# A change to a kernel

A Trainium2 kernel in Tile. Each change is traced through the code before it is run; then its result is given, and at the end why.

## The inputs

From the reference program:

~~~python
D_MODEL = 2048
BATCH = 1
SEQ = 256
DEPTH = 2
N_A_LAYERS = DEPTH // 2
N_B_LAYERS = DEPTH - N_A_LAYERS
RMS_EPS = 1e-6
ROPE_BASE = 10000.0
RET_HEADS = 8
RET_QK_DIM = D_MODEL // RET_HEADS
RET_V_DIM = 2 * D_MODEL // RET_HEADS
RET_CHUNK = 128
MLA_HEADS = D_MODEL // 128
MLA_NOPE_DIM = 128
MLA_ROPE_DIM = 64
MLA_V_DIM = 128
MLA_KV_RANK = 512
MLA_Q_RANK = 3 * MLA_KV_RANK
ATTN_BLOCK = 128
D_FF = 4 * D_MODEL
kernel_name = "yoco_retention_mla_hybrid"
_drawn_inputs = setup_inputs
def setup_inputs(seed: int = 0) -> dict:
    key = jax.random.key(seed)
    ks = jax.random.split(key, 24)
    f32 = jnp.float32
    out_gain = (2.0 * DEPTH) ** -0.5
    def w(k, shape, fan_in, gain=1.0):
        return jax.random.normal(k, shape, f32) * (gain * fan_in ** -0.5)
    def g(k, shape):
        return 1.0 + 0.02 * jax.random.normal(k, shape, f32)
    nA, nB = N_A_LAYERS, N_B_LAYERS
    ret_in_width = 2 * RET_HEADS * RET_QK_DIM + 2 * RET_HEADS * RET_V_DIM
    x = jax.random.normal(ks[0], (BATCH, SEQ, D_MODEL), f32)
    offset = jax.random.randint(ks[1], (BATCH, 1), 0, 1024, dtype=jnp.int32)
    positions = offset + jnp.arange(SEQ, dtype=jnp.int32)[None, :]
    return {
        "x": x,
        "positions": positions,
        "norm_mix": g(ks[2], (DEPTH, D_MODEL)),
        "norm_mlp": g(ks[3], (DEPTH, D_MODEL)),
        "ret_w_in": w(ks[4], (nA, D_MODEL, ret_in_width), D_MODEL),
        "ret_w_out": w(ks[5], (nA, RET_HEADS * RET_V_DIM, D_MODEL), RET_HEADS * RET_V_DIM, out_gain),
        "kv_norm_in": g(ks[6], (D_MODEL,)),
        "mla_w_kv_down": w(ks[7], (D_MODEL, MLA_KV_RANK + MLA_ROPE_DIM), D_MODEL),
        "mla_kv_norm": g(ks[8], (MLA_KV_RANK,)),
        "mla_w_kv_up": w(ks[9], (MLA_KV_RANK, MLA_HEADS * (MLA_NOPE_DIM + MLA_V_DIM)), MLA_KV_RANK),
        "mla_k_nope_norm": g(ks[10], (MLA_NOPE_DIM,)),
        "mla_k_pe_norm": g(ks[11], (MLA_ROPE_DIM,)),
        "mla_w_dq": w(ks[12], (nB, D_MODEL, MLA_Q_RANK), D_MODEL),
        "mla_q_norm": g(ks[13], (nB, MLA_Q_RANK)),
        "mla_w_uq": w(ks[14], (nB, MLA_Q_RANK, MLA_HEADS * (MLA_NOPE_DIM + MLA_ROPE_DIM)), MLA_Q_RANK),
        "mla_q_nope_norm": g(ks[15], (nB, MLA_NOPE_DIM)),
        "mla_q_pe_norm": g(ks[16], (nB, MLA_ROPE_DIM)),
        "mla_w_o": w(ks[17], (nB, MLA_HEADS * MLA_V_DIM, D_MODEL), MLA_HEADS * MLA_V_DIM, out_gain),
        "mlp_w1": w(ks[18], (DEPTH, D_MODEL, D_FF), D_MODEL),
        "mlp_w2": w(ks[19], (DEPTH, D_FF, D_MODEL), D_FF, out_gain),
    }
def setup_inputs(seed=0):
    import zlib
    import numpy as np
    out = dict(_drawn_inputs(seed))
    spreads = {}
    factors = {'norm_mix': 4.4,
     'norm_mlp': 3.551,
     'kv_norm_in': 8.0,
     'mla_kv_norm': 8.0,
     'mla_k_nope_norm': 8.0,
     'mla_k_pe_norm': 8.0,
     'mla_q_norm': 8.0,
     'mla_q_nope_norm': 8.0,
     'mla_q_pe_norm': 8.0}
    for name, (base, spread) in spreads.items():
        noise = np.random.default_rng([zlib.crc32(name.encode()), seed]).standard_normal(out[name].shape)
        drawn = base * np.exp(spread * noise) if base else spread * noise
        out[name] = jnp.asarray(drawn.astype(out[name].dtype))
    for name, factor in factors.items():
        out[name] = (out[name] * factor).astype(out[name].dtype)
    return out
~~~

## The kernel

This version passes the check below. Parts that the changes do not touch are left out, as marked.

~~~python
import itertools
import math
from contextlib import ExitStack
import numpy as np
import concourse.bass as bass
import concourse.tile as tile
from concourse import mybir
from concourse._compat import with_exitstack
F32 = mybir.dt.float32
F32R = mybir.dt.float32r
BF16 = mybir.dt.bfloat16
I32 = mybir.dt.int32
AF = mybir.ActivationFunctionType
ALU = mybir.AluOpType
AX = mybir.AxisListType
PSUM = bass.MemoryType.PSUM
P = 128
NT = 2
S = NT * P
D = 2048
KD = D // P
NB = 4
EPS = 1e-6
RH, RDK, RDV = 8, 256, 512
NOPE, ROPE, MV, KVR, QR = 128, 64, 128, 512, 1536
KV_NBS, Q_NB = (320, 256), 384
GROUPS = (4, 4, 4, 4)
SEVEN = (3, 5, 7)
PI = math.pi
G_MIX0, G_MLP0, G_KV, G_MIX1, G_MLP1 = 0, 16, 32, 48, 64
G_CKV, G_CQ, G_KN, G_QN, G_ALL = 80, 84, 96, 97, 98
C_INVR, C_INVM, C_MASK, C_ID, C_ALL = 0, 128, 160, 544, 672
MAGIC = 1.5 * 2.0**23
MAGIC_HI = 1.5 * 2.0**35
def _pi_parts():
    two_pi = 2 * PI
    c1 = round(two_pi * 2**9) / 2**9
    c2 = round((two_pi - c1) * 2**23) / 2**23
    return c1, c2, two_pi - c1 - c2
@with_exitstack
def yoco(ctx: ExitStack, tc: tile.TileContext, a):
    nc = tc.nc
    pool = ctx.enter_context(tc.tile_pool(name="sb", bufs=1))
    psum = ctx.enter_context(tc.tile_pool(name="ps", bufs=1, space=PSUM))
    def f2k(shape, name, dtype=F32):
        return pool.tile([P, *shape], dtype, tag="f2k", bufs=14, name=name)
    def small(w, name):
        return pool.tile([P, w], F32, tag="small", bufs=36, name=name)
    def shaped(t, shape):
        v = t[:, : math.prod(shape)]
        return v.rearrange("p (a b) -> p a b", a=shape[0]) if len(shape) == 2 else v
    def bank(tag, shape, name):
        t = psum.tile([P, 512], F32, tag=tag, bufs=4 if tag == "acc" else 2, name=name)
        return shaped(t, shape)
    def two_banks(name):
        return psum.tile([P, 2, 512], F32, tag="at", bufs=1, name=name)
    def act_tile(name, dtype=F32R):
        return pool.tile([P, 2, 2, S], dtype, tag="act", bufs=24, name=name)
    queue = []
    clock, count = [0], itertools.count()
    def later(n, fn):
        queue.append((clock[0] + n, next(count), fn))
    def run_first():
        i = min(range(len(queue)), key=lambda i: queue[i][:2])
        due, _, fn = queue.pop(i)
        fn()
    def tick():
        clock[0] += 1
        while queue and min(q[0] for q in queue) <= clock[0]:
            run_first()
    def need(items, n):
        while len(items) < n:
            run_first()
    gains = pool.tile([P, G_ALL], F32, name="gains")
    cst = pool.tile([P, C_ALL], F32, name="cst")
    pos_i = pool.tile([P, NT], I32, name="pos_i")
    gpe = pool.tile([P, 2 * ROPE], F32, name="gpe")
    nc.scalar.dma_start(gains, a["gains"])
    ident = cst[:, C_ID : C_ID + P]
    mask = cst[:, C_MASK : C_MASK + 3 * P]
    neg_half = pool.tile([P, 16], F32, name="neg_half")
    nc.gpsimd.memset(neg_half, -0.5)
    warm = small(1, "warm")
    nc.scalar.copy(warm, neg_half[:, 0:1])
    nc.gpsimd.dma_start(pos_i, a["pos"])
    nc.gpsimd.dma_start(cst[:, :C_MASK], a["cst"][:, :C_MASK])
    dram = ctx.enter_context(tc.tile_pool(name="dr", bufs=1, space=bass.MemoryType.DRAM))
    x_home = [[dram.tile([P, 512], F32, name=f"xh_{t}_{b}") for b in range(NB)] for t in range(NT)]
    x = [[None] * NB for t in range(NT)]
    def x_tiles(home, name, apart=0):
        def bring(b):
            both = act_tile(f"x_{name}{b}", F32)
            for t in range(NT):
                x[t][b] = both[:, t].rearrange("p i s -> p (i s)")
                nc.gpsimd.dma_start(x[t][b], home(t, b))
        for b in range(NB):
            if apart:
                later(b * apart, lambda b=b: bring(b))
            else:
                bring(b)
    def gain(col):
        return gains[:, col : col + 1]
    def rstd(total, n, w, name):
        m = small(w, f"{name}_m")
        nc.gpsimd.tensor_scalar(m, total, 1.0 / n, EPS, op0=ALU.mult, op1=ALU.add)
        r = small(w, f"{name}_r")
        nc.gpsimd.tensor_tensor(r, m, neg_half[:, :w], op=ALU.pow)
        return r
    def rstds(total, sizes, name):
        w = total.free_size()
        m, r = small(w, f"{name}_m"), small(w, f"{name}_r")
        view = m.rearrange("p (t i h) -> p t i h", t=NT, i=len(sizes))
        for i, n in enumerate(sizes):
            nc.vector.tensor_scalar(view[:, :, i], total[:, :, i], 1.0 / n, EPS, op0=ALU.mult, op1=ALU.add)
        nc.gpsimd.tensor_tensor(r, m, neg_half[:, :w], op=ALU.pow)
        return r.rearrange("p (t i h) -> p t i h", t=NT, i=len(sizes))
    def square_sum(src, acc, name):
        junk = pool.tile([P, 512], BF16, tag="junk", bufs=2, name=f"{name}_sq")
        nc.scalar.activation(junk[:, : src.free_size()], src, AF.Square, accum_out=acc)
    def split(h, l, src, scale=None):
        if scale is None:
            nc.scalar.copy(h, src)
            nc.vector.tensor_tensor(l, src, h.bitcast(F32), op=ALU.subtract)
        else:
            nc.scalar.activation(h, src, AF.Copy, scale=scale)
            nc.vector.scalar_tensor_tensor(
                l, src, scale, h.bitcast(F32), op0=ALU.mult, op1=ALU.subtract
            )
    def split_act(v, src, scales=(None, None)):
        if scales == (None, None):
            split(v[:, :, 0], v[:, :, 1], src)
        else:
            for j in range(2):
                split(v[:, j, 0], v[:, j, 1], src[:, j], scales[j])
    def transposed(srcs, name):
        tp = bank("tp", [2, S], name)
        for j in range(2):
            for t in range(NT):
                nc.tensor.transpose(tp[:, j, t * P : (t + 1) * P], srcs(t, j), ident)
        return tp
    def stream(w, chunk, cols, name, use, done=None, before=None):
        raw = pool.tile([P, 2048], F32, tag="raw", bufs=3, name=f"{name}_raw")
# ... lines 143 to 145 left out
        for half in range(2):
            wh = pool.tile([P, 1024], F32R, tag="wh", bufs=5, name=f"{name}_wh{half}")
            wl = pool.tile([P, 1024], F32R, tag="wl", bufs=5, name=f"{name}_wl{half}")
# ... lines 149 to 164 left out
        tick()
    def piece(w, chunk, acc, act, g, nk, nb, name, before=None, done=None):
        if before is None:
            need(act, 2 * g + 2)
        def use(half, wh, wl):
            for j in range(2):
                k = g * 4 + half * 2 + j
# ... lines 172 to 180 left out
        )
    def gemm_t(w, chunk0, act, nk, name, done):
        acc = accs(512, name)
        n = nk // 8
        for g in range(n):
            need(act, 4 * g + 4)
            def use(half, wh, wl):
                for j in range(4):
                    k = g * 8 + half * 4 + j
                    a = act[k // 2][:, k % 2]
                    for f in range(2):
                        cols = slice(j * 256 + f * P, j * 256 + (f + 1) * P)
                        def low():
                            nc.tensor.matmul(acc[f][:, 0:S], wl[:, cols], a[:, 0], start=False, stop=False)
                        if k > 0:
                            low()
                        nc.tensor.matmul(
                            acc[f], wh[:, cols], a.rearrange("p i s -> p (i s)"), start=k == 0, stop=k == nk - 1
                        )
                        if k == 0:
                            low()
            stream(w, chunk0 + g, 2048, f"{name}{g}", use, (lambda: done(acc)) if g == n - 1 else None)
    def quad(w, chunk, x, mm, name):
        raw = pool.tile([P, 2048], F32, tag="raw", bufs=3, name=f"{name}_raw")
        nc.sync.dma_start(raw, w[chunk])
        v, more = x
        def a(t, k):
            return [v[:, k, i, t * P : (t + 1) * P] for i in range(2)]
        def s(n):
            return [more[:, n // 2, i, n % 2 * P : (n % 2 + 1) * P] for i in range(2)]
        def parts(src, n, part):
            wh = pool.tile([P, 1024], F32R, tag="wh", bufs=5, name=f"{name}_wh{part}")
            wl = pool.tile([P, 1024], F32R, tag="wl", bufs=5, name=f"{name}_wl{part}")
            split(wh[:, : n * 512], wl[:, : n * 512], src)
            return [[i[:, j * 512 : (j + 1) * 512] for i in (wh, wl)] for j in range(n)]
        if more is None:
            b11, b22 = parts(raw[:, 0:1024], 2, 0)
            mm("c11", a(0, 0), b11)
            mm("c21", a(1, 0), b11)
            mm("c12", a(0, 1), b22)
            mm("c22", a(1, 1), b22)
            b12, b21 = parts(raw[:, 1024:], 2, 1)
            mm("c12", a(0, 0), b12)
            mm("c22", a(1, 0), b12)
            mm("c11", a(0, 1), b21)
            mm("c21", a(1, 1), b21)
            return
        b11, b22 = parts(raw[:, 0:1024], 2, 0)
        u = [pool.tile([P, 2, 512], F32, tag="us", bufs=2, name=f"{name}_u{i}") for i in range(2)]
        nc.vector.tensor_tensor(
            u[0], raw[:, 0:1024].rearrange("p (i n) -> p i n", i=2),
            raw[:, 1024:1536].unsqueeze(1).to_broadcast([P, 2, 512]), op=ALU.add,
        )
        nc.vector.tensor_tensor(u[1][:, 0], u[0][:, 0], raw[:, 512:1024], op=ALU.add)
        nc.vector.tensor_tensor(u[1][:, 1], u[1][:, 0], raw[:, 1536:], op=ALU.add)
        mm("p1", a(0, 0), b11)
        mm("c12", s(3), b22)
        (b21,) = parts(raw[:, 1536:], 1, 1)
        mm("c11", a(0, 1), b21)
        u2, u4 = parts(u[1].rearrange("p i n -> p (i n)"), 2, 2)
        mm("c21", a(1, 1), u4)
        mm("p6", s(2), u2)
        u1, u3 = parts(u[0].rearrange("p i n -> p (i n)"), 2, 3)
        mm("p5", s(1), u1)
        mm("p7", s(0), u3)
    def gemm_pair(w, chunk0, act, kinds, name, done):
        made = {}
        total, count = {}, {}
        for seven in kinds:
            for key in ("c11", "c12", "c21"):
                total[key] = total.get(key, 0) + (1 if seven else 2)
            for key in ("p1", "p5", "p6", "p7") if seven else ("c22", "c22"):
                total[key] = total.get(key, 0) + 1
        def get(key):
            if key not in made:
                if key in ("p6", "p7"):
                    both = two_banks(f"{name}_p67")
                    made["p6"], made["p7"] = both[:, 0], both[:, 1]
                else:
                    made[key] = bank("tp" if key[0] == "p" else "acc", [512], f"{name}_{key}")
            return made[key]
        def mm(key, lhs, rhs):
            dst, n = get(key), count.get(key, 0)
            count[key] = n + 1
            (ah, al), (bh, bl) = lhs, rhs
            nc.tensor.matmul(dst, ah, bh, start=n == 0, stop=False)
            nc.tensor.matmul(dst, ah, bl, start=False, stop=False)
            nc.tensor.matmul(dst, al, bh, start=False, stop=n == total[key] - 1)
        for i in range(len(kinds)):
            need(act, i + 1)
            quad(w, chunk0 + i, act[i], mm, f"{name}{i}")
            if i == len(kinds) - 1:
                queue.append((clock[0] + 1, -1, lambda: pair_out(made, name, done)))
            tick()
    def pair_out(c, name, done):
        o = {}
        for key in ("c22", "c12", "c11", "c21", "p1", "p5"):
            o[key] = f2k([512], f"{name}_{key}")
            nc.scalar.copy(o[key], c[key])
        v, u = (f2k([512], f"{name}_{i}") for i in "vu")
        nc.vector.tensor_tensor(v, c["p6"], o["p1"], op=ALU.add)
        nc.vector.tensor_tensor(u, c["p7"], v, op=ALU.add)
        def rest():
            nc.vector.tensor_tensor(v, o["p5"], v, op=ALU.subtract)
            nc.vector.tensor_tensor(o["p5"], o["p5"], u, op=ALU.subtract)
            done([[(o["c11"], o["p1"]), (o["c12"], v)], [(o["c21"], u), (o["c22"], o["p5"])]])
        later(1, rest)
    def summed(c):
        for row in c:
            for block in row:
                nc.vector.tensor_tensor(block[0], block[0], block[1], op=ALU.add)
        return [[block[0] for block in row] for row in c]
    def with_sums(blocks, name):
        blocks = blocks.rearrange("p j (t n) -> p (j t) n", t=NT)
        sums = f2k([4, P], f"{name}_sum")
        nc.vector.tensor_tensor(sums[:, 0:2], blocks[:, 0:2], blocks[:, 1:4:2], op=ALU.subtract)
        nc.vector.tensor_tensor(sums[:, 2], sums[:, 1], blocks[:, 0], op=ALU.subtract)
        nc.vector.tensor_tensor(sums[:, 3], blocks[:, 2], sums[:, 2], op=ALU.add)
        more = act_tile(f"{name}_more")
        split_act(more, sums.rearrange("p (j t) n -> p j (t n)", j=2))
        return more
    def accs(nb, name):
        return [bank("acc", [nb], f"{name}_acc{t}") for t in range(NT)]
    def gemm(w, chunk0, act, nk, nb, name, done, before=None):
        acc = accs(nb, name)
        n = nk // 4
        for g in range(n - 1):
            piece(w, chunk0 + g, acc, act, g, nk, nb, name, before)
        last_piece(w, chunk0, acc, act, nk, nb, name, done, before)
    def last_piece(w, chunk0, acc, act, nk, nb, name, done, before=None):
        g = nk // 4 - 1
        piece(w, chunk0 + g, acc, act, g, nk, nb, name, before, done)
    def gemm_blocks(w, chunk_of, act, nk, name, done):
        n = nk // 4
        first = [accs(512, f"{name}{b}") for b in range(2)]
        for b in range(2):
            for g in range(n - 1):
                piece(w, chunk_of(b) + g, first[b], act, g, nk, 512, f"{name}{b}")
        for b in range(2):
            last_piece(w, chunk_of(b), first[b], act, nk, 512, f"{name}{b}", lambda acc, b=b: done(b, acc))
        for b in range(2, NB):
            gemm(w, chunk_of(b), act, nk, 512, f"{name}{b}", lambda acc, b=b: done(b, acc))
    def x_block_t(blocks, b, g0s, outs, name, sums):
        for k2 in range(2):
# ... lines 325 to 327 left out
            for g0, out in zip(g0s, outs):
# ... lines 329 to 339 left out
                else:
                    split_act(v, tp, scales)
                    out.append((v, None))
    def x_rstd(ss, name):
        r = []
        for t in range(NT):
# ... lines 346 to 348 left out
        return r
    def add_to_x(acc, b, ss, name):
        for t in range(NT):
            for part in acc[t] if isinstance(acc[t], tuple) else (acc[t],):
                nc.vector.tensor_tensor(x[t][b], part, x[t][b], op=ALU.add)
            if ss is not None:
                square_sum(x[t][b], ss[t][:, b : b + 1], f"{name}_{t}{b}")
    def into_next(ss, g0s, outs, r, name, sums=False):
        def done(b, acc):
            add_to_x(acc, b, ss, name)
            blocks = [x[t][b] for t in range(NT)]
            for t in range(NT):
                nc.gpsimd.dma_start(x_home[t][b], blocks[t])
            later(1, lambda: x_block_t(blocks, b, g0s, outs, name, sums))
            if b == NB - 1:
                r.extend(x_rstd(ss, name))
        return done
    c1, c2, c3 = _pi_parts()
    pos_f = pool.tile([P, NT], F32, name="pos_f")
    def sincos(inv, w, name):
        n = NT * w
        def f2k(shape, name):
            return shaped(act_tile(name, F32).rearrange("p j i s -> p (j i s)"), shape)
# ... lines 372 to 385 left out
        part = f2k([2, n], f"{name}_part")
        def less(dst, src, kk, c):
            nc.gpsimd.tensor_scalar(part, kk, c, None, op0=ALU.mult)
            nc.gpsimd.tensor_tensor(dst, src, part, op=ALU.subtract)
        less(r, both, kh, c1)
        for kk, c in ((kl, c1), (kh, c2), (kl, c2), (k, c3)):
            less(r, r, kk, c)
        nc.gpsimd.tensor_scalar(r[:, 1], r[:, 1], PI / 2, None, op0=ALU.add)
        nc.gpsimd.tensor_scalar(k, r, 1 / (2 * PI), MAGIC, op0=ALU.mult, op1=ALU.add)
        nc.gpsimd.tensor_scalar(k, k, -MAGIC, None, op0=ALU.add)
        for c in (c1, c2 + c3):
            less(r, r, k, c)
        lim = 3.1415925
        nc.gpsimd.tensor_scalar(r, r, lim, -lim, op0=ALU.min, op1=ALU.max)
        def finish():
            sc = f2k([2, n], f"{name}_sc")
            nc.scalar.activation(sc, r, AF.Sin)
            return sc.rearrange("p i (t w) -> p i t w", t=NT)
        return finish
    scale = (NOPE + ROPE) ** -0.5
    rope_tab = pool.tile([P, 2, S], F32, tag="us", bufs=2, name="rope_tab")
    pe_tabs = [[pool.tile([P, 2, ROPE], F32, name=f"petab{t}{i}") for i in range(2)] for t in range(NT)]
    gqn = pool.tile([P, 1], F32, name="gqn")
    def mla_tables():
        sm = mla_sc[0]()
        for t in range(NT):
            for i, s in ((0, 1.0), (1, scale)):
                tab = pe_tabs[t][i]
                g = gpe[:, i * ROPE : (i + 1) * ROPE]
                for half in range(2):
                    cols = slice(half * 32, half * 32 + 32)
                    other = slice(32 - half * 32, 64 - half * 32)
                    nc.vector.scalar_tensor_tensor(
                        tab[:, 0, cols], sm[:, 1, t], s, g[:, cols], op0=ALU.mult, op1=ALU.mult
                    )
                    nc.vector.scalar_tensor_tensor(
                        tab[:, 1, cols], sm[:, 0, t], s * (2 * half - 1), g[:, other], op0=ALU.mult, op1=ALU.mult
                    )
    def ret_tables():
        nc.vector.tensor_copy(pos_f, pos_i)
        ret_sc.append(sincos(cst[:, C_INVR : C_INVR + 128], 128, "tr"))
    def scale_tables():
        r0.extend(x_rstd(ss0, "n0"))
        sc = ret_sc[0]()
        scaled = f2k([2, NT, P], "tr_scaled")
        for t in range(NT):
            nc.vector.tensor_scalar(scaled[:, :, t], sc[:, :, t], r0[t], None, op0=ALU.mult)
        def turn():
            nc.scalar.copy(rope_tab, transposed(lambda t, j: scaled[:, j, t], "tr_tp"))
        later(2, turn)
    act0, r0, y_act, ret_sc, mla_sc = [], [], [], [], []
    def first_inputs(c):
        t = f2k([2, S], f"x0t_{c}")
        nc.sync.dma_start(t, a["xt"][:, 2 * c : 2 * c + 2, :])
        v = act_tile(f"a0_{c}")
        split_act(v, t, [gain(G_MIX0 + 2 * c + j) for j in range(2)])
        act0.append(v)
    ss0 = [small(NB, f"ss0_{t}") for t in range(NT)]
    def x_in(t, b):
        return a["x"][t * P : (t + 1) * P, b * 512 : (b + 1) * 512]
    def load_x(b):
        for t in range(NT):
            x0 = f2k([512], f"x0_{t}{b}")
            nc.sync.dma_start(x0, x_in(t, b))
            square_sum(x0, ss0[t][:, b : b + 1], f"n0_{t}{b}")
    def start(half):
        first_inputs(half)
        if half == 3:
            ret_tables()
        if half == 7:
            nc.sync.dma_start(cst[:, C_MASK:], a["cst"][:, C_MASK:])
            nc.sync.dma_start(gpe, a["gpe"])
            for b in range(NB):
                later(1 + b, lambda b=b: load_x(b))
            later(4, scale_tables)
            later(12, lambda: mla_sc.append(sincos(cst[:, C_INVM : C_INVM + 32], 32, "tm")))
            later(20, mla_tables)
    def ret_rope(acc, out, name, wait):
        u = f2k([2, S], f"{name}_u")
        for i in range(2):
            nc.scalar.copy(u[:, i], acc[i][:, S:])
            nc.vector.tensor_tensor(u[:, i], acc[i][:, 0:S], u[:, i], op=ALU.add)
        def rotate():
            q = f2k([2, S], f"{name}_q")
            v = f2k([2, S], f"{name}_v")
            cos = rope_tab[:, 1].unsqueeze(1).to_broadcast([P, 2, S])
            nc.vector.tensor_tensor(q, u, cos, op=ALU.mult)
            for i in range(2):
                nc.vector.tensor_tensor(v[:, i], u[:, 1 - i], rope_tab[:, 0], op=ALU.mult)
            nc.vector.tensor_tensor(q[:, 0], q[:, 0], v[:, 0], op=ALU.subtract)
            nc.vector.tensor_tensor(q[:, 1], q[:, 1], v[:, 1], op=ALU.add)
            out.append(q)
        later(wait, rotate)
    def ret_scores(h, qk, out):
        dec = f2k([S], f"dec{h}")
        nc.sync.dma_start(dec, a["decay"][h])
        def go():
            q, k = qk
            sc = bank("tp", [3 * P], f"sc{h}")
            for m in range(NT):
                dst = sc[:, m * S : m * S + S - m * P]
                for j in range(2):
                    nc.tensor.matmul(dst, k[:, j, m * P : (m + 1) * P], q[:, j, m * P : S], start=j == 0, stop=j == 1)
            st = f2k([3 * P], f"st{h}")
            nc.vector.tensor_tensor(st[:, 0:S], sc[:, 0:S], dec, op=ALU.mult)
            nc.vector.tensor_tensor(st[:, S:], sc[:, S:], dec[:, 0:P], op=ALU.mult)
            sh = f2k([3 * P], f"sh{h}", F32R)
            sl = f2k([3 * P], f"sl{h}", F32R)
            split(sh, sl, st)
            out.extend((sh, sl))
        return go
    def ret_out(h, s, v, gate):
        o = two_banks(f"o{h}")
        ys = []
        for t in range(NT):
            for m in range(t + 1):
                lo = m * S + (t - m) * P
                sh, sl = (i[:, lo : lo + P] for i in s)
                vh, vl = v[m]
                nc.tensor.matmul(o[:, t], sh, vh, start=m == 0, stop=False)
                nc.tensor.matmul(o[:, t], sh, vl, start=False, stop=False)
                nc.tensor.matmul(o[:, t], sl, vh, start=False, stop=m == t)
        for t in range(NT):
            so = small(1, f"so{h}{t}")
            square_sum(o[:, t], so, f"o{h}{t}")
            ro = rstd(so, RDV, 1, f"o{h}{t}")
            y = f2k([512], f"y{h}{t}")
            nc.vector.scalar_tensor_tensor(y, o[:, t], ro, gate[t], op0=ALU.mult, op1=ALU.mult)
            ys.append(y)
        def turn():
            for k2 in range(2):
                tp = transposed(lambda t, j: ys[t][:, (2 * k2 + j) * P : (2 * k2 + j + 1) * P], f"ytp{h}{k2}")
                yt = act_tile(f"y{h}{k2}")
                split_act(yt, tp)
                y_act.append(yt)
        later(2, turn)
    for h in range(RH):
        qk, gate, v, s = [], [], [], []
        wait = 7 if h == 0 else 0
        def gated(acc, h=h, gate=gate, wait=wait):
            src = acc
            if wait:
                src = [f2k([512], f"gate_raw{t}") for t in range(NT)]
                for t in range(NT):
                    nc.scalar.copy(src[t], acc[t])
            def silu():
                for t in range(NT):
                    g = f2k([512], f"gate{h}{t}")
                    nc.scalar.activation(g, src[t], AF.Silu, scale=r0[t])
                    gate.append(g)
            later(wait, silu)
        def valued(acc, h=h, v=v, s=s, gate=gate):
            for t in range(NT):
                vh = f2k([512], f"vh{h}{t}", F32R)
                vl = f2k([512], f"vl{h}{t}", F32R)
                split(vh, vl, acc[t], r0[t])
                v.append((vh, vl))
            later(1, lambda: ret_out(h, s, v, gate))
        def keyed(acc, h=h, qk=qk, s=s, wait=wait):
            ret_rope(acc, qk, f"rk{h}", max(wait - 4, 0))
            later(max(wait - 4, 0) + 1, ret_scores(h, qk, s))
        gemm(a["ret_w_gv"], h * 4, act0, KD, 512, f"rg{h}", gated, None if h else start)
        gemm_t(
            a["ret_w_qk"], h * 2, act0, KD, f"rq{h}",
            lambda acc, h=h, qk=qk, wait=wait: ret_rope(acc, qk, f"rq{h}", max(wait - 2, 0)),
        )
        gemm_t(a["ret_w_qk"], (RH + h) * 2, act0, KD, f"rk{h}", keyed)
        gemm(a["ret_w_gv"], (RH + h) * 4, act0, KD, 512, f"rv{h}", valued)
    ss = [small(NB, f"ss1_{t}") for t in range(NT)]
    act, r = [], []
    x_tiles(x_in, "ro")
    gemm_blocks(
        a["ret_w_out"], lambda b: b * 8, y_act, 32, "ro", into_next(ss, [G_MLP0], [act], r, "n1", True)
    )
    def mlp(layer, act, r, done):
        w1, w2 = a[f"mlp_w1_{layer}"], a[f"mlp_w2_{layer}"]
        f0 = 0
        for gi, nf in enumerate(GROUPS):
            hid, blocks = [], []
            kinds = [i in SEVEN for i in range(2 * nf)]
            last = gi == len(GROUPS) - 1
            def up(c, p, hid=hid, blocks=blocks):
                need(r, NT)
                c = summed(c)
                for t in range(NT):
                    for i in range(2):
                        nc.scalar.activation(c[t][i], c[t][i], AF.Relu, scale=r[t])
                def turn(i):
                    for q in (2 * i, 2 * i + 1):
                        name = f"hid{layer}_{p}{q}"
                        tp = transposed(
                            lambda t, j: c[t][q // 2][:, (q % 2 * 2 + j) * P : (q % 2 * 2 + j + 1) * P], f"{name}_tp"
                        )
                        u = f2k([2, S], f"{name}_u")
                        nc.scalar.activation(u, tp, AF.Square)
                        v = act_tile(name)
                        split_act(v, u)
                        blocks.append((v, with_sums(u, name) if len(blocks) in SEVEN else None))
                        hid.append(v)
                later(0, lambda: turn(0))
                later(1, lambda: turn(1))
            for p in range(f0 // 2, (f0 + nf) // 2):
                gemm_pair(
                    w1, p * 8, act, [i in SEVEN for i in range(8)], f"u{layer}_{p}", lambda c, p=p, up=up: up(c, p)
                )
            if last:
                x_tiles(lambda t, b: x_home[t][b], f"mlp{layer}", 2)
            for p in range(2):
                if last and p:
                    for b in (2, 3):
                        need(hid, 2 * nf)
                        gemm(
                            a[f"mlp_w2t_{layer}"], (b - 2) * nf, hid, 4 * nf, 512, f"d{layer}_{gi}{b}",
                            lambda acc, b=b: done(b, acc),
                        )
                    continue
                def add(c, p=p, last=last):
                    for j in range(2):
                        b = 2 * p + j
                        if last:
                            later(2 * j, lambda b=b, j=j: done(b, [c[t][j] for t in range(NT)]))
                            continue
                        for t in range(NT):
                            for part in c[t][j]:
                                nc.gpsimd.dma_start(x_home[t][b], part, accum_op=ALU.add)
                gemm_pair(w2, p * 32 + 2 * f0, blocks, kinds, f"d{layer}_{gi}{p}", add)
            f0 += nf
    ss = [small(NB, f"ss2_{t}") for t in range(NT)]
    act_kv, act_q, r2 = [], [], []
    mlp(0, act, r, into_next(ss, [G_KV, G_MIX1], [act_kv, act_q], r2, "n2"))
    need(r2, 2)
    def pe_rope(dst, u, src, t, i, heads):
        def tab(j, lo, n):
            return pe_tabs[t][i][:, j, lo : lo + n].unsqueeze(1).to_broadcast([P, heads, n])
        nc.vector.tensor_tensor(dst, src, tab(0, 0, 64), op=ALU.mult)
        nc.vector.tensor_tensor(u[:, :, 0:32], src[:, :, 32:64], tab(1, 0, 32), op=ALU.mult)
        nc.vector.tensor_tensor(u[:, :, 32:64], src[:, :, 0:32], tab(1, 32, 32), op=ALU.mult)
        nc.vector.tensor_tensor(dst, dst, u, op=ALU.add)
    down = [[], []]
    sck = [small(2, f"sck{t}") for t in range(NT)]
    rc, ckv = [], []
    kpe_t = pool.tile([P, 2, S], F32R, name="kpe_t")
# ... lines 628 to 653 left out
        def turn():
            tp = transposed(lambda t, j: kps[t][:, j].rearrange("p h c -> p (h c)"), "kpe_tp")
            nc.scalar.copy(kpe_t, tp)
            for k2 in range(2):
                tp = transposed(lambda t, j: down[t][k2][:, j * P : (j + 1) * P], f"ckvtp{k2}")
                v = act_tile(f"ckv{k2}")
                split_act(v, tp, [gain(G_CKV + 2 * k2 + j) for j in range(2)])
                ckv.append(v)
# ... lines 662 to 665 left out
    cq, rq = [], []
# ... lines 667 to 677 left out
        def turn():
            for k2 in range(2):
                tp = transposed(lambda t, j: cqb[t][:, (2 * k2 + j) * P : (2 * k2 + j + 1) * P], f"cqtp{b}{k2}")
                v = act_tile(f"cq{b}{k2}")
                split_act(v, tp, [gain(G_CQ + b * 4 + 2 * k2 + j) for j in range(2)])
                cq.append(v)
# ... lines 684 to 686 left out
    k_t, v_s, vs = [], [], []
    def keyed(acc, b):
        if b % 2 == 0:
            vs.append(act_tile(f"v{b}", F32))
        vt = vs[-1][:, b % 2].rearrange("p t (h c) -> p t h c", h=2)
        v_s.append(vt)
        kr = []
        s2 = small(2 * NT, f"skn{b}").rearrange("p (t i h) -> p t i h", t=NT, i=1)
        for t in range(NT):
            src = acc[t].rearrange("p (h c) -> p h c", h=2)
            k = f2k([2, 2, NOPE], f"kn{b}{t}")
            nc.scalar.activation(k[:, 0], src[:, :, 0:NOPE], AF.Copy, scale=rc[t])
            nc.scalar.activation(vt[:, t], src[:, :, NOPE:], AF.Copy, scale=rc[t])
            nc.vector.tensor_tensor(k[:, 1], k[:, 0], k[:, 0], op=ALU.mult)
            nc.vector.reduce_sum(s2[:, t, 0], k[:, 1], axis=AX.X)
            kr.append(k)
        rn = rstds(s2, [NOPE], f"kn{b}")
        for t in range(NT):
            k = kr[t]
            nc.vector.tensor_tensor(
                k[:, 1], k[:, 0], rn[:, t, 0].unsqueeze(2).to_broadcast([P, 2, NOPE]), op=ALU.mult
            )
        def turn():
            tp = transposed(lambda t, j: kr[t][:, 1, j], f"kntp{b}")
            kt = act_tile(f"kt{b}")
            split(kt[:, 0], kt[:, 1], tp, gain(G_KN))
            k_t.append(kt)
        later(2, turn)
    for b in range(8):
        gemm(a["mla_w_kv_up"], b, ckv, 4, 512, f"ku{b}", lambda acc, b=b: keyed(acc, b))
    nc.vector.tensor_scalar(gqn, gain(G_QN), scale, None, op0=ALU.mult)
    o_act = []
    def query(acc, b):
# ... lines 720 to 746 left out
        def turn():
            tp = transposed(lambda t, j: qr[t][0][:, j, 0:NOPE], f"qntp{b}")
            raw = f2k([2, S], f"qt{b}")
            nc.scalar.activation(raw, tp, AF.Copy, scale=gqn)
            qt = [f2k([2, S], f"qt{b}{i}", F32R) for i in range(2)]
            split(qt[0], qt[1], raw)
            later(1, lambda: turn_pe(qt))
        def turn_pe(qt):
            tp = transposed(lambda t, j: qr[t][1][:, j].rearrange("p i c -> p (i c)"), f"qptp{b}")
            qpe = f2k([2, S], f"qpe{b}", F32R)
            nc.scalar.copy(qpe, tp)
            later(2, lambda: score(b, qt, qpe))
        later(3, turn)
    def score(b, qt, qpe):
        sc = two_banks(f"s{b}")
        for hh in range(2):
            for t in range(NT):
                dst = sc[:, hh, t * P : t * P + (t + 1) * P]
                qs = slice(t * P, (t + 1) * P)
                n = (t + 1) * P
                qh, ql = (i[:, hh, qs] for i in qt)
                kh, kl = (k_t[b][:, i, hh, :n] for i in range(2))
                nc.tensor.matmul(dst, qh, kh, start=True, stop=False)
                nc.tensor.matmul(dst, qh, kl, start=False, stop=False)
                nc.tensor.matmul(dst, ql, kh, start=False, stop=False)
# ... lines 772 to 794 left out
        def turn():
            pt = []
            for hh in range(2):
                tp = bank("tp", [3 * P], f"ptp{b}{hh}")
                for i, src in enumerate((p[0][:, hh], p[1][:, hh, 0:P], p[1][:, hh, P:])):
                    nc.tensor.transpose(tp[:, i * P : (i + 1) * P], src, ident)
                o = f2k([3 * P], f"pt{b}{hh}")
                nc.scalar.copy(o, tp)
                pt.append(o)
            later(2, lambda: values(b, pt))
        later(3, turn)
    def values(b, pt):
        o = bank("tp", [2, S], f"ao{b}")
        for hh in range(2):
            nc.tensor.matmul(o[:, hh], v_s[b][:, 0, hh], pt[hh][:, 0:S], start=True, stop=False)
            nc.tensor.matmul(o[:, hh, P:S], v_s[b][:, 1, hh], pt[hh][:, S:], start=False, stop=True)
        v = act_tile(f"ot{b}")
        split_act(v, o)
        o_act.append(v)
    for b in range(8):
        gemm(a["mla_w_uq"], b * 3, cq, 12, Q_NB, f"uq{b}", lambda acc, b=b: query(acc, b))
    ss = [small(NB, f"ss3_{t}") for t in range(NT)]
    act, r = [], []
    x_tiles(lambda t, b: x_home[t][b], "wo")
    gemm_blocks(a["mla_w_o"], lambda b: b * 4, o_act, KD, "wo", into_next(ss, [G_MLP1], [act], r, "n3", True))
    def finish(b, acc):
        add_to_x(acc, b, None, "")
        for t in range(NT):
            nc.sync.dma_start(a["out"][t * P : (t + 1) * P, b * 512 : (b + 1) * 512], x[t][b])
    mlp(1, act, r, finish)
    while queue:
        run_first()
def _chunks(w, nb, kb=4):
    k, n = w.shape
    w = w.reshape(k // (kb * P), kb, P, n // nb, nb).transpose(3, 0, 2, 1, 4)
    return np.ascontiguousarray(w).reshape(-1, P, kb * nb)
def _quads(w):
    k, n = w.shape
    w = w.reshape(k // 256, 2, P, n // 1024, 2, 512).transpose(3, 0, 2, 1, 4, 5)
    w = np.stack([w[:, :, :, 0, 0], w[:, :, :, 1, 1], w[:, :, :, 0, 1], w[:, :, :, 1, 0]], axis=3)
    return np.ascontiguousarray(w).reshape(-1, P, 2048)
# ... lines 836 to 842 left out
    cst = np.zeros((P, C_ALL), f)
# ... lines 844 to 852 left out
def kernel(**inputs):
    import concourse.bacc as bacc
    from concourse.bass_utils import run_bass_kernel_spmd
    g = {n: np.asarray(v) for n, v in inputs.items()}
    x = g["x"][0]
    def cols(v):
        return v.reshape(-1, P).T
    mix, mlp = g["norm_mix"], g["norm_mlp"]
    gains = np.concatenate(
        [cols(v) for v in (
            mix[0], mlp[0], g["kv_norm_in"], mix[1], mlp[1], g["mla_kv_norm"], g["mla_q_norm"][0],
            g["mla_k_nope_norm"], g["mla_q_nope_norm"][0],
        )], axis=1)
    gpe = np.concatenate([g["mla_k_pe_norm"], g["mla_q_pe_norm"][0]])
    cst, dec = _constants()
    w_in = g["ret_w_in"][0]
    arrays = {
        "x": x,
        "xt": x.T.reshape(KD, P, S).transpose(1, 0, 2),
        "pos": g["positions"].reshape(NT, P).T,
        "gains": gains,
        "gpe": np.broadcast_to(gpe, (P, 2 * ROPE)),
        "cst": cst,
        "decay": dec,
        "ret_w_qk": _chunks(w_in[:, : 2 * RH * RDK], RDK, 8),
        "ret_w_gv": _chunks(np.concatenate([w_in[:, -RH * RDV :], w_in[:, 2 * RH * RDK : -RH * RDV]], axis=1), RDV),
        "ret_w_out": _chunks(g["ret_w_out"][0], 512),
        "mla_w_kv_up": _chunks(g["mla_w_kv_up"], 512),
        "mla_w_dq": _chunks(g["mla_w_dq"][0], 512),
        "mla_w_uq": _chunks(g["mla_w_uq"][0], Q_NB),
        "mla_w_o": _chunks(g["mla_w_o"][0], 512),
    }
    down = g["mla_w_kv_down"]
    arrays["mla_w_kv_down_0"] = _chunks(np.concatenate([down[:, :256], down[:, 512:]], axis=1), KV_NBS[0])
    arrays["mla_w_kv_down_1"] = _chunks(down[:, 256:512], KV_NBS[1])
    for i in range(2):
        arrays[f"mlp_w1_{i}"] = _quads(g["mlp_w1"][i])
        arrays[f"mlp_w2_{i}"] = _quads(g["mlp_w2"][i])
        arrays[f"mlp_w2t_{i}"] = _chunks(g["mlp_w2"][i][-512 * GROUPS[-1] :, 1024:], 512)
    arrays = {n: np.ascontiguousarray(v) for n, v in arrays.items()}
    nc = bacc.Bacc("TRN2", target_bir_lowering=False, num_devices=1)
    aps = {
        n: nc.dram_tensor(f"in_{n}", v.shape, mybir.dt.from_np(v.dtype), kind="ExternalInput").ap()
        for n, v in arrays.items()
    }
    aps["out"] = nc.dram_tensor("out_0", (S, D), F32, kind="ExternalOutput").ap()
# ... lines 899 to 903 left out
~~~

## The check

Each version is built for the chip and then run in the instruction-level simulator with its race detector on. The run must end, and the outputs must be finite and agree with the reference within bounds. A version can fail by a data race, a semaphore race, a deadlock, NaN or inf, wrong values, a read of memory that it has not written, or a refusal by the build. The simulator fills memory that was never written with NaN and refuses most reads of bytes that still belong to an earlier tile. Tile gives a tile its slot at its first write; tiles of one tag take their slots in the order in which the code first writes them, while other ready work may be reordered; a deadlock over slots is found when the kernel is built.

## Change 1, to the kernel above

~~~diff
--- before.py
+++ after.py
@@ -82,22 +82,25 @@
     nc.gpsimd.memset(neg_half, -0.5)
     warm = small(1, "warm")
     nc.scalar.copy(warm, neg_half[:, 0:1])
-    nc.gpsimd.dma_start(pos_i, a["pos"])
-    nc.gpsimd.dma_start(cst[:, :C_MASK], a["cst"][:, :C_MASK])
     dram = ctx.enter_context(tc.tile_pool(name="dr", bufs=1, space=bass.MemoryType.DRAM))
     x_home = [[dram.tile([P, 512], F32, name=f"xh_{t}_{b}") for b in range(NB)] for t in range(NT)]
     x = [[None] * NB for t in range(NT)]
-    def x_tiles(home, name, apart=0):
+    def x_tiles(name):
         def bring(b):
             both = act_tile(f"x_{name}{b}", F32)
             for t in range(NT):
                 x[t][b] = both[:, t].rearrange("p i s -> p (i s)")
-                nc.gpsimd.dma_start(x[t][b], home(t, b))
+                nc.gpsimd.dma_start(x[t][b], x_home[t][b])
         for b in range(NB):
-            if apart:
-                later(b * apart, lambda b=b: bring(b))
-            else:
-                bring(b)
+            later(2 * b, lambda b=b: bring(b))
+    def to_home(c, p):
+        for j in range(2):
+            for t in range(NT):
+                for part in c[t][j]:
+                    nc.gpsimd.dma_start(x_home[t][2 * p + j], part, accum_op=ALU.add)
+    def into_x(done, c, p):
+        for j in range(2):
+            later(2 * j, lambda j=j: done(2 * p + j, [c[t][j] for t in range(NT)]))
     def gain(col):
         return gains[:, col : col + 1]
     def rstd(total, n, w, name):
@@ -115,7 +118,7 @@
         nc.gpsimd.tensor_tensor(r, m, neg_half[:, :w], op=ALU.pow)
         return r.rearrange("p (t i h) -> p t i h", t=NT, i=len(sizes))
     def square_sum(src, acc, name):
-        junk = pool.tile([P, 512], BF16, tag="junk", bufs=2, name=f"{name}_sq")
+        junk = pool.tile([P, 512], BF16, tag="junk", bufs=1, name=f"{name}_sq")
         nc.scalar.activation(junk[:, : src.free_size()], src, AF.Square, accum_out=acc)
     def split(h, l, src, scale=None):
         if scale is None:
@@ -268,7 +271,8 @@
             nc.tensor.matmul(dst, al, bh, start=False, stop=n == total[key] - 1)
         for i in range(len(kinds)):
             need(act, i + 1)
-            quad(w, chunk0 + i, act[i], mm, f"{name}{i}")
+            v, more = act[i]
+            quad(w, chunk0 + i, (v, more if kinds[i] else None), mm, f"{name}{i}")
             if i == len(kinds) - 1:
                 queue.append((clock[0] + 1, -1, lambda: pair_out(made, name, done)))
             tick()
@@ -403,7 +407,7 @@
             return sc.rearrange("p i (t w) -> p i t w", t=NT)
         return finish
     scale = (NOPE + ROPE) ** -0.5
-    rope_tab = pool.tile([P, 2, S], F32, tag="us", bufs=2, name="rope_tab")
+    rope_tab = pool.tile([P, 2, S], F32, name="rope_tab")
     pe_tabs = [[pool.tile([P, 2, ROPE], F32, name=f"petab{t}{i}") for i in range(2)] for t in range(NT)]
     gqn = pool.tile([P, 1], F32, name="gqn")
     def mla_tables():
@@ -433,13 +437,20 @@
         def turn():
             nc.scalar.copy(rope_tab, transposed(lambda t, j: scaled[:, j, t], "tr_tp"))
         later(2, turn)
-    act0, r0, y_act, ret_sc, mla_sc = [], [], [], [], []
+    act0, sums0, r0, ret_sc, mla_sc = [], [], [], [], []
     def first_inputs(c):
         t = f2k([2, S], f"x0t_{c}")
         nc.sync.dma_start(t, a["xt"][:, 2 * c : 2 * c + 2, :])
         v = act_tile(f"a0_{c}")
         split_act(v, t, [gain(G_MIX0 + 2 * c + j) for j in range(2)])
         act0.append(v)
+        sums0.append(None)
+        if c in SEVEN:
+            def sum_up():
+                for j in range(2):
+                    nc.scalar.activation(t[:, j], t[:, j], AF.Copy, scale=gain(G_MIX0 + 2 * c + j))
+                sums0[c] = with_sums(t, f"a0s_{c}")
+            later(9 + c, sum_up)
     ss0 = [small(NB, f"ss0_{t}") for t in range(NT)]
     def x_in(t, b):
         return a["x"][t * P : (t + 1) * P, b * 512 : (b + 1) * 512]
@@ -451,15 +462,20 @@
     def start(half):
         first_inputs(half)
         if half == 3:
+            nc.sync.dma_start(pos_i, a["pos"])
+            nc.sync.dma_start(cst, a["cst"])
+            nc.sync.dma_start(gpe, a["gpe"])
+        if half == 5:
             ret_tables()
         if half == 7:
-            nc.sync.dma_start(cst[:, C_MASK:], a["cst"][:, C_MASK:])
-            nc.sync.dma_start(gpe, a["gpe"])
             for b in range(NB):
-                later(1 + b, lambda b=b: load_x(b))
-            later(4, scale_tables)
+                later(2 + b, lambda b=b: load_x(b))
+            later(5, scale_tables)
             later(12, lambda: mla_sc.append(sincos(cst[:, C_INVM : C_INVM + 32], 32, "tm")))
             later(20, mla_tables)
+            for b in range(NB):
+                for t in range(NT):
+                    later(20 + b, lambda t=t, b=b: nc.gpsimd.dma_start(x_home[t][b], x_in(t, b)))
     def ret_rope(acc, out, name, wait):
         u = f2k([2, S], f"{name}_u")
         for i in range(2):
@@ -494,7 +510,7 @@
             split(sh, sl, st)
             out.extend((sh, sl))
         return go
-    def ret_out(h, s, v, gate):
+    def ret_out(h, s, v, gate, y_act):
         o = two_banks(f"o{h}")
         ys = []
         for t in range(NT):
@@ -516,47 +532,76 @@
             for k2 in range(2):
                 tp = transposed(lambda t, j: ys[t][:, (2 * k2 + j) * P : (2 * k2 + j + 1) * P], f"ytp{h}{k2}")
                 yt = act_tile(f"y{h}{k2}")
-                split_act(yt, tp)
-                y_act.append(yt)
+                more = None
+                if len(y_act) in (SEVEN if h < RH // 2 else SEVEN[1:]):
+                    u = f2k([2, S], f"yu{h}{k2}")
+                    nc.scalar.copy(u, tp)
+                    split_act(yt, u)
+                    more = with_sums(u, f"y{h}{k2}")
+                else:
+                    split_act(yt, tp)
+                y_act.append((yt, more))
         later(2, turn)
+    ss = [small(NB, f"ss1_{t}") for t in range(NT)]
+    act, r = [], []
+    halves = [[], []]
+    def ret_projected(h, qk, gate, v, s):
+        wait = 0 if h else 7
+        def keyed(acc):
+            ret_rope(acc, qk, f"rk{h}", max(wait - 4, 0))
+            later(max(wait - 4, 0) + 1, ret_scores(h, qk, s))
+        gemm_t(a["ret_w_qk"], h * 2, act0, KD, f"rq{h}", lambda acc: ret_rope(acc, qk, f"rq{h}", max(wait - 2, 0)))
+        gemm_t(a["ret_w_qk"], (RH + h) * 2, act0, KD, f"rk{h}", keyed)
+    def ret_valued(src, h, s, v, gate):
+        for t in range(NT):
+            vh = f2k([512], f"vh{h}{t}", F32R)
+            vl = f2k([512], f"vl{h}{t}", F32R)
+            split(vh, vl, src[t], r0[t])
+            v.append((vh, vl))
+        later(1, lambda: ret_out(h, s, v, gate, halves[h // 4]))
+    def ret_out_half(i):
+        w = a["ret_w_out"]
+        if i:
+            x_tiles("ro")
+        for p in range(2):
+            first = SEVEN[1:] if i else SEVEN
+            def done(c, p=p):
+                into_x(into_next(ss, [G_MLP0], [act], r, "n1", True), c, p) if i else to_home(c, p)
+            gemm_pair(w, p * 16 + 8 * i, halves[i], [k in first for k in range(8)], f"ro{i}{p}", done)
     for h in range(RH):
         qk, gate, v, s = [], [], [], []
-        wait = 7 if h == 0 else 0
-        def gated(acc, h=h, gate=gate, wait=wait):
-            src = acc
-            if wait:
+        if h == 0:
+            def gated(acc, gate=gate):
                 src = [f2k([512], f"gate_raw{t}") for t in range(NT)]
                 for t in range(NT):
                     nc.scalar.copy(src[t], acc[t])
-            def silu():
-                for t in range(NT):
-                    g = f2k([512], f"gate{h}{t}")
-                    nc.scalar.activation(g, src[t], AF.Silu, scale=r0[t])
-                    gate.append(g)
-            later(wait, silu)
-        def valued(acc, h=h, v=v, s=s, gate=gate):
+                def silu():
+                    for t in range(NT):
+                        g = f2k([512], f"gate0{t}")
+                        nc.scalar.activation(g, src[t], AF.Silu, scale=r0[t])
+                        gate.append(g)
+                later(7, silu)
+            gemm(a["ret_w_gv0"], 0, act0, KD, 512, "rg0", gated, start)
+            ret_projected(h, qk, gate, v, s)
+            gemm(
+                a["ret_w_gv0"], 4, act0, KD, 512, "rv0",
+                lambda acc, v=v, s=s, gate=gate: ret_valued(acc, 0, s, v, gate),
+            )
+            continue
+        def paired(c, h=h, gate=gate, v=v, s=s):
+            c = summed(c)
             for t in range(NT):
-                vh = f2k([512], f"vh{h}{t}", F32R)
-                vl = f2k([512], f"vl{h}{t}", F32R)
-                split(vh, vl, acc[t], r0[t])
-                v.append((vh, vl))
-            later(1, lambda: ret_out(h, s, v, gate))
-        def keyed(acc, h=h, qk=qk, s=s, wait=wait):
-            ret_rope(acc, qk, f"rk{h}", max(wait - 4, 0))
-            later(max(wait - 4, 0) + 1, ret_scores(h, qk, s))
-        gemm(a["ret_w_gv"], h * 4, act0, KD, 512, f"rg{h}", gated, None if h else start)
-        gemm_t(
-            a["ret_w_qk"], h * 2, act0, KD, f"rq{h}",
-            lambda acc, h=h, qk=qk, wait=wait: ret_rope(acc, qk, f"rq{h}", max(wait - 2, 0)),
-        )
-        gemm_t(a["ret_w_qk"], (RH + h) * 2, act0, KD, f"rk{h}", keyed)
-        gemm(a["ret_w_gv"], (RH + h) * 4, act0, KD, 512, f"rv{h}", valued)
-    ss = [small(NB, f"ss1_{t}") for t in range(NT)]
-    act, r = [], []
-    x_tiles(x_in, "ro")
-    gemm_blocks(
-        a["ret_w_out"], lambda b: b * 8, y_act, 32, "ro", into_next(ss, [G_MLP0], [act], r, "n1", True)
-    )
+                nc.scalar.activation(c[t][0], c[t][0], AF.Silu, scale=r0[t])
+                gate.append(c[t][0])
+            ret_valued([c[t][1] for t in range(NT)], h, s, v, gate)
+        ret_projected(h, qk, gate, v, s)
+        if h == RH // 2:
+            ret_out_half(0)
+        need(r0, NT)
+        while None in [sums0[k] for k in SEVEN]:
+            run_first()
+        gemm_pair(a["ret_w_gv"], (h - 1) * 8, list(zip(act0, sums0)), [k in SEVEN for k in range(8)], f"rp{h}", paired)
+    ret_out_half(1)
     def mlp(layer, act, r, done):
         w1, w2 = a[f"mlp_w1_{layer}"], a[f"mlp_w2_{layer}"]
         f0 = 0
@@ -585,11 +630,12 @@
                 later(0, lambda: turn(0))
                 later(1, lambda: turn(1))
             for p in range(f0 // 2, (f0 + nf) // 2):
+                seven = SEVEN if p or layer else SEVEN[1:]
                 gemm_pair(
-                    w1, p * 8, act, [i in SEVEN for i in range(8)], f"u{layer}_{p}", lambda c, p=p, up=up: up(c, p)
+                    w1, p * 8, act, [i in seven for i in range(8)], f"u{layer}_{p}", lambda c, p=p, up=up: up(c, p)
                 )
             if last:
-                x_tiles(lambda t, b: x_home[t][b], f"mlp{layer}", 2)
+                x_tiles(f"mlp{layer}")
             for p in range(2):
                 if last and p:
                     for b in (2, 3):
@@ -600,14 +646,7 @@
                         )
                     continue
                 def add(c, p=p, last=last):
-                    for j in range(2):
-                        b = 2 * p + j
-                        if last:
-                            later(2 * j, lambda b=b, j=j: done(b, [c[t][j] for t in range(NT)]))
-                            continue
-                        for t in range(NT):
-                            for part in c[t][j]:
-                                nc.gpsimd.dma_start(x_home[t][b], part, accum_op=ALU.add)
+                    into_x(done, c, p) if last else to_home(c, p)
                 gemm_pair(w2, p * 32 + 2 * f0, blocks, kinds, f"d{layer}_{gi}{p}", add)
             f0 += nf
     ss = [small(NB, f"ss2_{t}") for t in range(NT)]
@@ -750,12 +789,10 @@
             nc.scalar.activation(raw, tp, AF.Copy, scale=gqn)
             qt = [f2k([2, S], f"qt{b}{i}", F32R) for i in range(2)]
             split(qt[0], qt[1], raw)
-            later(1, lambda: turn_pe(qt))
-        def turn_pe(qt):
             tp = transposed(lambda t, j: qr[t][1][:, j].rearrange("p i c -> p (i c)"), f"qptp{b}")
             qpe = f2k([2, S], f"qpe{b}", F32R)
             nc.scalar.copy(qpe, tp)
-            later(2, lambda: score(b, qt, qpe))
+            later(3, lambda: score(b, qt, qpe))
         later(3, turn)
     def score(b, qt, qpe):
         sc = two_banks(f"s{b}")
@@ -815,7 +852,7 @@
         gemm(a["mla_w_uq"], b * 3, cq, 12, Q_NB, f"uq{b}", lambda acc, b=b: query(acc, b))
     ss = [small(NB, f"ss3_{t}") for t in range(NT)]
     act, r = [], []
-    x_tiles(lambda t, b: x_home[t][b], "wo")
+    x_tiles("wo")
     gemm_blocks(a["mla_w_o"], lambda b: b * 4, o_act, KD, "wo", into_next(ss, [G_MLP1], [act], r, "n3", True))
     def finish(b, acc):
         add_to_x(acc, b, None, "")
@@ -866,6 +903,9 @@
     gpe = np.concatenate([g["mla_k_pe_norm"], g["mla_q_pe_norm"][0]])
     cst, dec = _constants()
     w_in = g["ret_w_in"][0]
+    gv = np.stack(
+        [w_in[:, -RH * RDV :].reshape(D, RH, RDV), w_in[:, 2 * RH * RDK : -RH * RDV].reshape(D, RH, RDV)], axis=2
+    )
     arrays = {
         "x": x,
         "xt": x.T.reshape(KD, P, S).transpose(1, 0, 2),
@@ -875,8 +915,9 @@
         "cst": cst,
         "decay": dec,
         "ret_w_qk": _chunks(w_in[:, : 2 * RH * RDK], RDK, 8),
-        "ret_w_gv": _chunks(np.concatenate([w_in[:, -RH * RDV :], w_in[:, 2 * RH * RDK : -RH * RDV]], axis=1), RDV),
-        "ret_w_out": _chunks(g["ret_w_out"][0], 512),
+        "ret_w_gv0": _chunks(gv[:, 0].reshape(D, 2 * RDV), RDV),
+        "ret_w_gv": _quads(gv[:, 1:].reshape(D, (RH - 1) * 2 * RDV)),
+        "ret_w_out": _quads(g["ret_w_out"][0]),
         "mla_w_kv_up": _chunks(g["mla_w_kv_up"], 512),
         "mla_w_dq": _chunks(g["mla_w_dq"][0], 512),
         "mla_w_uq": _chunks(g["mla_w_uq"][0], Q_NB),
~~~

### Trace

1. Hunks in order.
- `pos_i` and `cst` loads leave the Pool queue.
- `x_tiles` reads only `x_home`, staggered by 2 ticks; `to_home` and `into_x` are new.
- `junk` goes to one buffer.
- `gemm_pair` masks `more` by `kinds[i]`.
- `rope_tab` gets its own 2 KiB instead of a "us" slot.
- `sums0`/`sum_up` hold `x0t_3,5,7` (f2k) and add three "act" tiles.
- `start` loads constants at half 3, and `scale_tables` comes one tick later. `x_in` is copied to `x_home`.
- Heads 1..7 use `gemm_pair` for gate and value. The output projection becomes two halves of quads.
- The first MLP pair of layer 0 uses `SEVEN[1:]`.
- `turn_pe` is merged into `turn`.
- Host weights are regrouped.

2. SBUF bytes, since growth is tight. Tags: f2k 14*2048=28672, act 24*4096=98304, raw 3*8192=24576, wh and wl 10*4096=40960, us 8192, junk 1024, sum 201728. Singles rounded to 32: gains 416, cst 2688, pos_i 32, gpe 512, neg_half 64, pos_f 32, petabs 2048, gqn 32, kpe_t 2048, rope_tab 2048, sum 9920. The widest visible `small` is 4 floats; 8 floats would give 36*32=1152. Total 212800, against about 208 KiB. It fits narrowly on these assumptions. The junk cut pays half of `rope_tab`. Omitted lines could hold a tile, but the diff adds none there.

3. Constants. `pos_i`, `cst`, `gpe` are written at half 3; `ret_tables` reads `pos_i` at half 5, and `ident` is first used by `scale_tables`' `turn`. Written first under the same names: closed.

4. Is `rope_tab` written before `rotate`? `start(7)` runs at clock 3, `scale_tables` is due 8, and its `turn` is due 10. `load_x(3)` is also due 8 with a smaller count, so it runs first. Head 0: rq chunks run at clocks 4 and 5. If `stream` queues `done` at clock+1, as `pair_out` is queued, `rotate` is due 6+5=11 and k's is 8+3=11. `silu` is 4+7=11. All follow 10. Where `stream` calls `done` is left out; an immediate call would put `rotate` at 10 with an earlier count, before the table. This remains a margin of one tick that the print does not settle.

5. Does f2k (14) overflow at head 0? At clock 12 `ret_valued` runs first. Live: gates 2, q, k, dec, x0t 3, vh/vl 4 = 12. `st` makes 13. `sh` is 14, and `sl` would be 15, but q, k and dec die once `st` is written, so `sl` finds a slot. At 13 `sum_up(3)` has gates 2, sh/sl 2, v 4, x0t 3, sum 1 = 12. Closed without a cycle.

6. `sum_up` scales `t` in place after `split_act` read it; Tile orders this. `c` is local to `first_inputs`. `sum_up` is due at 13, 16 and 19. Head 1 starts its pair at clock 16, and `while None in [...]` runs the queue until all three exist before `zip` copies them. Closed.

7. The "tp" tag has two banks; `p1` and `p5` hold both from the first seven-kind k until `pair_out`. Does a transpose fall inside that window? Let L be the clock of k=7. `pair_out` L+1, `rest` L+2, `ret_out` L+3, its `turn` L+5. The next head's projections use L+1..L+4 and its k=0 is at L+5, so `turn` precedes it. Scores are due L+6, before k=1. For `ret_out_half(0)` at h=4 the same times hold. For head 1, the forced loop drains scores (17) first; `mla_tables` (23) uses no PSUM.

8. After head 7, `ro10` k=0 is at L+1, and `turn` at L+5 comes before k=4; the first seven is k=5 at L+6. `ro11`: `done(0)` L+2, `x_block_t` L+3, `done(1)` L+4, `x_block_t` L+5, again before k=5. `u0_0` repeats this with b=2,3 and also uses `SEVEN[1:]`. The "at" pair: `ret_out` at L+3 precedes `p6`. So `SEVEN[1:]` is what closes the window.

9. "act" (24 slots). At h=4: act0 8+3, halves[0] 8+3 = 22. Half 1 holds 6+1 (heads 4..6) beside act0's 11 = 18, after half 0's readers were issued. In `ro11`: halves[1] 10, x 4, early act 5 = 19. The retained mla sincos tiles exist only while few y tiles do. No cycle.

10. Do kinds and `more` agree? `len(y_act)` is 3, 5, 7 for heads 0..3 and 5, 7 for heads 4..7; `first` is `SEVEN` or `SEVEN[1:]` to match. For layer 0 p=0, index 3 may carry sums, and the new `(v, more if kinds[i] else None)` makes `quad` agree with `total`. Closed.

11. Layout. `gv` is [D, 8, 2, 512]; head 0 gives chunks 0..3 gate and 4..7 value, as called. `_quads` puts the 1024-column block outermost with 8 k-pairs, so `(h-1)*8` selects head h, gate in column 0 and value in column 1. `ret_w_out` has 16 k-pairs per block; `p*16+8*i` takes rows 2048*i on. `c[t][0]` is gate, `c[t][1]` value.

12. `x_home`. Copies come at 23..26, and the first `accum_op` add only at h=4; each reader is a Tile DRAM tile access. The Trainium skill warns that an accumulating DMA beside another access to the same bytes loses writes unless the earlier semaphore is waited for; tile tracking supplies that wait. Accumulate is on `nc.gpsimd`, the legal issuer. `ro01`'s `rest` ran during `rp4`, so `x_tiles("ro")` reads x plus half 0. The later store replaces the block by the full sum. Every contribution is counted once.

13. Pair f2k: sh/sl 2 + `pair_out` 8 = 10. After `summed`, four die; vh/vl bring 10 at most, then y adds 2 while the values die. In `ro00` the parts die at their DMAs. Closed.

14. Merged `turn`: two `transposed` calls rotate two tp banks. `score` stays 3 ticks after `turn`. `qpe` follows `raw`'s death, and the source tiles of `qr` die a tick earlier, so pressure does not rise. `x_tiles("wo")` runs over ticks 0..6, before any `done`.

15. Arithmetic: gate and value now use the same seven-product form as the MLP, with split operands; Silu is applied after the sum with scale r0, as before. The error should remain small.

16. Forecast: no certain fault was found. The riskiest new access is the y transposes beside the pairs holding "tp", closed by `first = SEVEN[1:] if i else SEVEN`. Remaining doubts are the narrow margin and the unseen timing of `done`. A pass is expected.

Verdict before the run: it passes the check (chance of passing: 80 in 100).

### Result

The version read memory that it had not written, or went out of bounds.

~~~text
RuntimeError: Attempt to read data for sbuf tensor ss2_0_6475 (id: 1238) accessed memory that's potentially conflicting with
  - o21_m_2151 (line 48, id: 405)
~~~

## Trying a fix

A read of `ss2_0` (id 1238) meets bytes of `o21_m` (id 405). Line 48, given for the latter, is the return of `small`, the tag both share. In `ret_out_half`, change 1 calls `into_next(ss, ...)` inside `done`, so the enclosing `ss` is looked up only then. For `ro10` it is `ss1`. For `ro11`, the last `tick` runs `pair_out`, which leaves `rest` one tick later; meanwhile `ss` is rebound to `ss2` and `mlp(0, ...)` starts. `rest` then puts blocks 2 and 3 into `ss2`, and `x_rstd` likely reads four columns, two of them unwritten. Both pairs need `ss1`. Binding one consumer at entry supplies it and fixes `act` and `r` too. The printed `into_next` calls elsewhere are evaluated when passed.

~~~diff
--- before.py
+++ after.py
@@ -562,4 +562,5 @@
     def ret_out_half(i):
         w = a["ret_w_out"]
+        into = into_next(ss, [G_MLP0], [act], r, "n1", True)
         if i:
             x_tiles("ro")
@@ -567,5 +568,5 @@
             first = SEVEN[1:] if i else SEVEN
             def done(c, p=p):
-                into_x(into_next(ss, [G_MLP0], [act], r, "n1", True), c, p) if i else to_home(c, p)
+                into_x(into, c, p) if i else to_home(c, p)
             gemm_pair(w, p * 16 + 8 * i, halves[i], [k in first for k in range(8)], f"ro{i}{p}", done)
     for h in range(RH):
~~~

All four blocks now add their square sums to `ss1`, and `x_rstd` reads the columns those writes filled. `ss2` stays untouched until the MLP's own results. The patch adds no tile and no instruction; `ss1` lives a few ticks longer among 36 `small` slots. The failing version had already been built, so a slot deadlock is unlikely. What remains is a later fault in the MLP or attention part that the early stop hid. Chance of passing: 90 in 100.

The patched version passed the check.

The run confirms that the late lookup was the whole fault for the check; the patched version was not run on a chip. The patch cures it: `into` is built while `ss` still names the `ss1_` tiles, and change 1 stays whole. It gives up no overlap. `ret_out_half(0)` builds an `into` that it does not use. What `x_rstd` reads rests on left-out lines, and the try says likely. `act` and `r` needed no repair: both are assigned again only after `mlp(0, ...)`, so the late call still found the right lists.

## Why change 1 failed

A free name in a Python closure is looked up when the closure runs, while an argument is evaluated when the call is made. Here the closure is the deferred `done`, and the name is `ss`, a variable of `yoco` that is assigned again for the `ss2_` and the `ss3_` tiles.

Before the change, `into_next` was called as an argument of `gemm_blocks`, so its own parameter held the right list however late the last block completed.

A chip would be harmed (not run): the norm would be computed from stale bytes and half the squares.

The trace in hindsight. No step visited the free names of the new `done(c, p=p)`. Step 8 had the decisive timing: "`u0_0` repeats this with b=2,3". That places the completion of `ro11` inside `mlp(0, ...)`, yet the step asked only about the PSUM banks. Step 12 followed x into the tiles and the store back, but not the sums of squares that `add_to_x` writes beside them.

Step 16 therefore named the wrong access as riskiest. Its doubt about the margin did not matter: the sum in step 2 recounts correctly, and the patched version, which adds no tile, passed.

To carry over. When a change moves a call such as `into_next(ss, ...)` from an argument into a deferred closure, list the closure's free names and compare the tick at which it runs with every later assignment to each name. Bound defaults like `p=p` protect only the names they list.
